# A change to a kernel

A Trainium2 kernel in Tile. Each change is traced through the code before it is run; then its result is given, and at the end why.

## The inputs

From the reference program:

~~~python
D_MODEL = 1024
BATCH = 1
SEQ = 1024
DEPTH = 1
N_HEADS = 8
HEAD_DIM = 64
ATT_WIDTH = N_HEADS * HEAD_DIM
PATTERNS = ((128, 1), (512, 4), (2048, 16))
SSM_GROUPS = 16
SSM_GROUP_CH = 16
SSM_WIDTH = SSM_GROUPS * SSM_GROUP_CH
SSM_STATE = 64
D_FF = 2048
CONV_W = 3
IN_WIDTH = 3 * ATT_WIDTH + SSM_WIDTH + 2 * D_MODEL
EPS = 1e-6
NEG_INF = -1e30
kernel_name = "gated_dilated_attn_s5_hybrid_block"
_drawn_inputs = setup_inputs
def setup_inputs(seed: int = 0) -> dict:
    key = jax.random.key(seed)
    ks = jax.random.split(key, 32)
    f32 = jnp.float32
    L, D, G, N, C = DEPTH, D_MODEL, SSM_GROUPS, SSM_STATE, SSM_GROUP_CH
    nrm = lambda k, shape, sc: jax.random.normal(k, shape, f32) * sc
    inp = {}
    inp["x"] = nrm(ks[0], (BATCH, SEQ, D), 1.0)
    inp["c"] = nrm(ks[1], (BATCH, D), 1.0)
    inp["w_ada"] = nrm(ks[2], (L, D, 6 * D), 0.5 * D ** -0.5)
    inp["b_ada"] = nrm(ks[3], (L, 6 * D), 0.02)
    inp["g_mix"] = 1.0 + nrm(ks[4], (L, D), 0.02)
    inp["w_in"] = nrm(ks[5], (L, D, IN_WIDTH), D ** -0.5)
    inp["b_gate"] = nrm(ks[6], (L, 2 * D), 0.02)
    inp["a_re"] = -0.5 + nrm(ks[7], (L, G, N), 0.01)
    inp["a_im"] = jnp.pi * jnp.arange(N, dtype=f32)[None, None, :] + nrm(ks[8], (L, G, N), 0.01)
    inp["log_dt"] = jax.random.uniform(ks[9], (L, G), f32, math.log(1e-3), math.log(1e-1))
    inp["b_re"] = nrm(ks[10], (L, G, N, C), (2 * C) ** -0.5)
    inp["b_im"] = nrm(ks[11], (L, G, N, C), (2 * C) ** -0.5)
    inp["c_re"] = nrm(ks[12], (L, G, C, N), (2 * N) ** -0.5)
    inp["c_im"] = nrm(ks[13], (L, G, C, N), (2 * N) ** -0.5)
    inp["d_skip"] = nrm(ks[14], (L, SSM_WIDTH), 1.0)
    inp["w_glu"] = nrm(ks[15], (L, SSM_WIDTH, SSM_WIDTH), SSM_WIDTH ** -0.5)
    inp["b_glu"] = nrm(ks[16], (L, SSM_WIDTH), 0.02)
    inp["w_proj_att"] = nrm(ks[17], (L, ATT_WIDTH, D), ATT_WIDTH ** -0.5)
    inp["w_proj_ssm"] = nrm(ks[18], (L, SSM_WIDTH, D), SSM_WIDTH ** -0.5)
    inp["w_out"] = nrm(ks[19], (L, D, D), D ** -0.5)
    inp["g_ffn"] = 1.0 + nrm(ks[20], (L, D), 0.02)
    inp["w_up"] = nrm(ks[21], (L, D, 2 * D_FF), D ** -0.5)
    inp["w_conv"] = nrm(ks[22], (L, CONV_W, D_FF), CONV_W ** -0.5)
    inp["b_conv"] = nrm(ks[23], (L, D_FF), 0.02)
    inp["w_down"] = nrm(ks[24], (L, D_FF, D), D_FF ** -0.5)
    inp["g_final"] = 1.0 + nrm(ks[25], (D,), 0.02)
    return inp
def setup_inputs(seed=0):
    import zlib
    import numpy as np
    out = dict(_drawn_inputs(seed))
    spreads = {}
    factors = {'b_ada': 3.139,
     'g_mix': 8.0,
     'b_gate': 8.0,
     'a_re': 64.0,
     'a_im': 64.0,
     'log_dt': 64.0,
     'b_re': 64.0,
     'b_im': 64.0,
     'c_re': 64.0,
     'c_im': 64.0,
     'b_glu': 30.879,
     'g_ffn': 8.0,
     'b_conv': 23.106,
     'g_final': 7.808}
    for name, (base, spread) in spreads.items():
        noise = np.random.default_rng([zlib.crc32(name.encode()), seed]).standard_normal(out[name].shape)
        drawn = base * np.exp(spread * noise) if base else spread * noise
        out[name] = __import__('jax').numpy.asarray(drawn.astype(out[name].dtype))
    for name, factor in factors.items():
        out[name] = (out[name] * factor).astype(out[name].dtype)
    return out
~~~

## The kernel

This version passes the check below. Parts that the changes do not touch are left out, as marked.

~~~python
import math
from contextlib import ExitStack
import numpy as np
import concourse.bass as bass
import concourse.tile as tile
from concourse import mybir
from concourse.masks import make_identity
F32 = mybir.dt.float32
R32 = mybir.dt.float32r
AF = mybir.ActivationFunctionType
OP = mybir.AluOpType
PSUM = bass.MemoryType.PSUM
P = 128
D = 1024
S = 1024
KT = D // P
HF = 512
NH = 8
HD = 64
G = 16
NS = 64
C = 16
T = 8
J = S // T
DFF = 2048
FT = DFF // P
EPS = 1e-6
BIG = 1e30
WARM = 26
DOTS = ((5, 3), (5, 6), (6, 1), (6, 3), (7, 2), (7, 2), (7, 3), (7, 5))
POOL_DOTS = (4,)
STATS = ((7, 0),)
A2PACE, A2AHEAD, A2DELAY = 8.0, 2, 0.0
LEAD, FILL_PACE, SCORE_PACE = 9, 1.55, 1.2
SLOW_PACE, LAST_PACE, SLOW_END = 1.52, 0.5, 60
S5_LAG, S5_Y = 2.0, 2.0
C_BADA, C_GMIX, C_GFFN, C_GFIN, C_BGATE, C_BGLU, C_BCONV, C_WCONV = 0, 48, 56, 64, 72, 88, 90, 106
NCOL = 154
TWO_PI = 2.0 * math.pi
PI_1 = 6.28125
PI_2 = float(np.float32(np.round((TWO_PI - PI_1) * 2 ** 20) / 2 ** 20))
PI_3 = TWO_PI - PI_1 - PI_2
MAGIC = 1.5 * 2.0 ** 23
PI_IN = 3.1415925
class Weights:
    def __init__(self, b, items):
# ... lines 47 to 56 stand in the diff
                break
            self.held[second] = self.nl
            if second:
                t = b.raw2.tile([P, 1024], F32, name="wraw2", tag="wraw2")
            else:
                t = b.raw.tile([P, 1024], F32, name="wraw", tag="wraw")
            b.nc.sync.dma_start(t[:, :cols], ap)
            self.raw[self.nl] = t
            self.nl += 1
    def _split_to(self, n):
        b, nc = self.b, self.b.nc
        while self.ns < min(n, len(self.items)):
            self.finish()
            self._load_to(self.ns + 1)
            cols = self.items[self.ns][1]
            raw = self.raw.pop(self.ns)
            if self.ns >= self.small and ((self.ns - self.small) % 3 == 0 or self.wide + 2 <= self.ns < self.wide + 4 or
                                          self.ns >= len(self.items) - 2):
                w = b.A([P, 2, 1024], R32, "whA")
            else:
                w = b.whl.tile([P, 2, 1024], R32, name="whl", tag="whl")
            self.done[self.ns] = w
            lo = nc.vector if self.small + 1 < self.ns < self.small + KT + 1 else nc.gpsimd
            self.ns += 1
            self.pending = self._parts(w, raw, cols, lo, 256 if self.slow else cols, self.ns)
            if self.slow:
                b.spawn(self.pending)
            else:
                self.finish()
    def _parts(self, w, raw, cols, lo, step, n):
        nc = self.b.nc
        for c in range(0, cols, step):
            cs = slice(c, c + step)
            nc.scalar.activation(w[:, 0, cs], raw[:, cs], AF.Copy)
            lo.tensor_sub(w[:, 1, cs], raw[:, cs], w[:, 0, cs].bitcast(F32))
            if c + step == cols:
                self._load_to(n + 2)
            yield 0.8
    def finish(self):
        if self.pending is not None:
            self.b.drain(self.pending)
            for _ in self.pending:
                pass
            self.pending = None
    def get(self, i):
        self._split_to(i + 1)
        if self.ns == i + 1:
            self.finish()
        return self.done.pop(i)
    def prefetch(self, n):
        self._split_to(n)
class Builder:
    def __init__(self, tc, I, O):
        self.tc, self.nc, self.I, self.O = tc, tc.nc, I, O
        self.clock = 0.0
        self.bg = []
    def unit(self, us):
        self.clock += us
        for t in list(self.bg):
            while t in self.bg and t[1] <= self.clock:
                try:
                    t[1] = self.clock + next(t[0])
                except StopIteration:
                    self.bg.remove(t)
    def spawn(self, gen, delay=0.0):
        self.bg.append([gen, self.clock + delay])
    def drain(self, *gens):
        for t in list(self.bg):
            if not gens or t[0] in gens:
                for _ in t[0]:
                    pass
                self.bg.remove(t)
        if self.bg and not gens:
            self.drain()
    def ps(self, tag):
        return self.psum.tile([P, HF], F32, name="ps_" + tag, tag=tag, bufs={"mm": 2, "s": 2, "t": 2, "o": 2}[tag])
    def A(self, shape, dt, name="pgA"):
        return self.pgA.tile(shape, dt, name=name, tag="A")
    def B(self, shape, dt, name="pgB"):
        return self.pgB.tile(shape, dt, name=name, tag="B")
    def tp(self, dt=F32, shape=None):
        return self.tpp.tile(shape or [P, HF], dt, name="tp", tag="tp")
    def mm3(self, ps, wh, wl, xh, xl, first, last):
        nc = self.nc
        nc.tensor.matmul(ps, wh, xh, start=first, stop=False)
        nc.tensor.matmul(ps, wh, xl, start=False, stop=False)
        nc.tensor.matmul(ps, wl, xh, start=False, stop=last)
    def group(self, ps, w, kt, X, hf, c0=0):
        for k in range(kt):
            xh, xl = X(k, hf)
# ... lines 147 to 152 stand in the diff
def body(tc, I, O, dbg=None):
    b = Builder(tc, I, O)
    nc = tc.nc
    with ExitStack() as ctx:
        ctx.enter_context(tc.manual_schedule())
        cst = ctx.enter_context(tc.tile_pool(name="cst", bufs=1))
        b.whl = ctx.enter_context(tc.tile_pool(name="whl", bufs=2))
        b.pgA = ctx.enter_context(tc.tile_pool(name="pgA", bufs=17))
        b.pgB = ctx.enter_context(tc.tile_pool(name="pgB", bufs=6))
        b.raw = ctx.enter_context(tc.tile_pool(name="raw", bufs=1))
        b.psum = ctx.enter_context(tc.tile_pool(name="psum", bufs=1, space=PSUM))
        b.dram = ctx.enter_context(tc.tile_pool(name="dram", bufs=1, space=bass.MemoryType.DRAM))
        cpage = b.A([P, 2, D], F32, "cpage")
        load_c(b, cpage[:, 0])
        cols = cst.tile([P, NCOL], F32, name="cols")
        nc.sync.dma_start(cols, I["cols"])
        b.cols = cols
        p1 = ExitStack()
        pg1 = p1.enter_context(tc.tile_pool(name="pg1", bufs=1))
        b.tpp = p1.enter_context(tc.tile_pool(name="tp1", bufs=3))
        xs = [b.B([P, S], F32, "xk") if k < 6 else pg1.tile([P, S], F32, name=f"x{k}") for k in range(KT)]
        spar = cst.tile([P, 3, G], F32, name="spar")
        items = []
        for p in range(1, 4):
            items += [(I["wq"][p], 1024), (I["wk"][p], 1024)]
        items += [(I["wus"][1], 1024)]
        i_att = len(items) + 5
        att_order = "g0 g1 g2 p0 p1 p2 g3 p3 g4 p4 g5 p5 g6 p6 g7 p7".split()
        for it in att_order:
            m = int(it[1])
            items += [(I["wga"][m], 1024) if it[0] == "g" else (I["wpa"][m], 512)]
        i_mrg = len(items)
        merge_order = "g0 g1 g2 glu g3 g4 p0 g5 p2 g6 p4 g7 p6".split()
        for it in merge_order:
            items += [(I["wglu"], 512) if it == "glu" else (I["wgs"][int(it[1])], 1024) if it[0] == "g" else
                      (I["wps"][int(it[1]) // 2], 512)]
# ... lines 189 to 202 stand in the diff
        b.nones = cst.tile([P, P], F32, name="nones")
        nc.vector.memset(b.nones, -1.0)
        b.epsc = cst.tile([P, 1], F32, name="epsc")
        nc.vector.memset(b.epsc, EPS)
        mod = cst.tile([P, 48], F32, name="mod")
        gs1 = cst.tile([P, KT], F32, name="gs1")
        gs2 = cst.tile([P, KT], F32, name="gs2")
        mcol = cst.tile([P, 16, 4], F32, name="mcol")
        csil = cpage[:, 1]
        nc.scalar.activation(csil, cpage[:, 0], AF.Silu)
        wps = b.ps("o")
        for _ in range(WARM):
            nc.tensor.matmul(wps[:, :P], b.nones, b.nones, start=True, stop=True)
        halves = [slice(0, HF), slice(HF, S)]
        rr = pg1.tile([P, S], F32, name="rr")
        rows, raws = {}, {}
        def load_row(j):
            if j % 2 == 0:
                page = b.A([P, 2, D], F32, "ada")
                rows[j], rows[j + 1] = page[:, 0], page[:, 1]
            nc.sync.dma_start(rows[j], I["wada"][j * P:(j + 1) * P])
        def load_w(i):
            t = b.raw.tile([P, 1024], F32, name="wraw", tag="wraw") if i % 2 else \
                pg1.tile([P, 1024], F32, name="wvx", tag="wvx")
            src = I["w0"][i] if i < 4 else I["wv"][i - 4]
            for cs in halves if i == 0 else [slice(0, 1024)]:
                nc.sync.dma_start(t[:, cs], src[:, cs])
            raws[i] = t
        def split_w(i):
            raw = raws.pop(i)
            w = b.whl.tile([P, 2, 1024], R32, name="whl", tag="whl") if i in (0, 1, 5) else b.A([P, 2, 1024], R32, "whA")
            for cs in halves if i == 0 else [slice(0, 1024)]:
                nc.scalar.activation(w[:, 0, cs], raw[:, cs], AF.Copy)
                nc.gpsimd.tensor_sub(w[:, 1, cs], raw[:, cs], w[:, 0, cs].bitcast(F32))
                if i == 0:
                    xg_hi(0, [halves[1]] if cs.start == 0 else [])
            return w
        def xg_hi(k, parts):
            if k not in xg:
                xg[k] = b.A([P, 2, S], R32, "xg")
            for hs in parts:
                nc.scalar.activation(xg[k][:, 0, hs], xs[k][:, hs], AF.Copy, scale=gs1[:, k:k + 1])
        def row_dot(j):
            row = rows.pop(j)
            if j in POOL_DOTS:
                nc.gpsimd.tensor_mul(row, row, csil)
                nc.scalar.activation(row, row, AF.Copy, accum_out=mod[:, j:j + 1])
            else:
                ada_dot(nc, mod, j, row, csil)
            if j >= KT:
                nc.vector.tensor_add(mod[:, j:j + 1], mod[:, j:j + 1], cols[:, j:j + 1])
        def load_x(k):
            load_row(KT + k)
            nc.sync.dma_start(xs[k], I["xT"][k])
# ... lines 257 to 260 left out
        nc.sync.dma_start(spar, I["spar"])
        sqp = b.A([P, 2, S], F32, "sq")
        b0 = {k: b.ps(tag) for k, tag in zip(((1, 0), (2, 0), (0, 0), (3, 0), (1, 1), (2, 1), (0, 1)),
                                             ("s", "s", "t", "t", "mm", "mm", "o"))}
        w0, xg = [], {}
        def prep_a(k):
            row_dot(KT + k)
            nc.vector.tensor_scalar(gs1[:, k:k + 1], mod[:, KT + k:KT + k + 1], 1.0, cols[:, C_GMIX + k:C_GMIX + k + 1],
                                    op0=OP.add, op1=OP.mult)
            if k == 0:
                xg_hi(0, halves[:1])
# ... lines 272 to 289 left out
        late = {}
        for fn, at in ((row_dot, DOTS), (stats, STATS)):
# ... lines 292 to 323 left out
        for e in range(2):
            page = b.A([P, 4, HF], F32, "t0")
# ... lines 326 to 379 left out
        def put_v(t):
            if not V:
                V.extend(b.A([P, 8, 2, P], R32, "V") for _ in range(4))
            src = vps[t].rearrange("p (h d) -> p h d", h=8)
# ... lines 384 to 422 left out
        for hf in range(2):
# ... lines 424 to 464 left out
                vps += [b.ps(t) for t in ("mm", "mm", "o", "o")]
# ... lines 466 to 491 left out
                    ps = b.ps("mm")
# ... lines 493 to 498 left out
            ps = b.ps("mm")
# ... lines 500 to 524 left out
                        ps = b.ps("mm")
# ... lines 526 to 532 left out
        W.slow = True
        attention(b, V, QK, Oat, pS, near, far, ident, mcol, fill)
        W.finish()
        W.slow = False
# ... lines 537 to 542 left out
        b.raw2 = ctx.enter_context(tc.tile_pool(name="raw2", bufs=1))
# ... lines 544 to 564 left out
        def gate_ssm(m, wg):
            if m % 2 == 0:
                page = b.A([P, 2, S], F32, "sg")
                sgs[m], sgs[m + 1] = page[:, 0], page[:, 1]
            sig = sgs[m]
            for hf in range(2):
                ps = b.ps("mm")
                b.run(b.group(ps, wg, KT, U, hf))
                nc.scalar.activation(sig[:, hf * HF:(hf + 1) * HF], ps, AF.Sigmoid,
                                     bias=cols[:, C_BGATE + KT + m:C_BGATE + KT + m + 1])
# ... lines 575 to 595 left out
        def gen_ada():
            order = list(range(16, 24)) + list(range(32, 40))
# ... lines 598 to 606 left out
        def add_bias(j0, j1):
            nc.vector.tensor_add(mod[:, j0:j1], mod[:, j0:j1], cols[:, C_BADA + j0:C_BADA + j1])
        def gen_ada2(j0, pace, ahead):
            page = b.A([P, 2, D], F32, "cpage")
            load_c(b, page[:, 0])
            ld = []
            def load():
                ld.append(b.A([P, 2, D], F32, "ada2"))
                wa = I["wada"]
                nc.sync.dma_start(ld[-1], bass.AP(tensor=wa.tensor, offset=wa.offset + (j0 + 2 * len(ld) - 2) * P * D,
                                                  ap=[[D, P], [P * D, 2], [1, D]]))
            for n in range(ahead):
                yield pace / 2
                load()
            yield 6.0
            c2 = silu_of(b, page)
            for n in range(4):
                if len(ld) < min(4, n + 1 + ahead):
                    load()
                for q in range(2):
                    yield pace / 2
                    ada_dot(nc, mod, j0 + 2 * n + q, ld[n][:, q], c2)
            add_bias(j0, j0 + 8)
        for n, it in enumerate(merge_order):
            w = W.get(iw + n)
            if it == "glu":
                b.drain()
                W.prefetch(iw + n + 2)
                s5.glu(w)
                cs = b.B([P, 2, HF], F32, "cs")
                csl = cs.rearrange("p a b -> p (a b)")
                load_c(b, csl)
                for hf in range(2):
                    t = b.tp()
                    nc.scalar.activation(t, cs[:, hf], AF.Sigmoid)
                    nc.vector.tensor_mul(cs[:, hf], cs[:, hf], t)
                b.spawn(gen_ada())
            elif it[0] == "g":
                W.prefetch(iw + n + 2)
                gate_ssm(int(it[1]), w)
            else:
# ... lines 648 to 651 left out
                W.prefetch(iw + n + 2)
                for m in range(2):
                    proj_ssm(int(it[1]) + m, w, m * 256)
                    if n == len(merge_order) - 1:
                        W.prefetch(iw + n + 3)
        b.drain()
        for fn in lows:
            fn()
        add_bias(16, 24)
        add_bias(32, 40)
        nc.vector.scalar_tensor_tensor(gs2, mod[:, 32:40], 1.0, cols[:, C_GFFN:C_GFFN + KT], op0=OP.add, op1=OP.mult)
        p3.close()
        zs.clear()
        u.clear()
        Tm.clear()
        if dbg == "merged":
            for m in range(KT):
                for q in range(2):
                    nc.sync.dma_start(O["dbg"][m, q], merged[m][:, q].bitcast(F32))
            nc.sync.dma_start(O["mod"], mod)
            return
        p5 = ctx.enter_context(tc.tile_pool(name="p5", bufs=3))
# ... lines 674 to 680 stand in the diff
        ga2 = gen_ada2(24, A2PACE, A2AHEAD)
        b.spawn(ga2, A2DELAY)
        def residual(ps, m, hs, gate):
            nc.vector.scalar_tensor_tensor(h[m][:, hs], ps, mod[:, gate + m:gate + m + 1], h[m][:, hs],
                                           op0=OP.mult, op1=OP.add)
            if m == 0:
                nc.scalar.activation(acc[:, hs], h[m][:, hs], AF.Square)
            elif m < KT - 1:
                sq = b.tp()
                nc.scalar.activation(sq, h[m][:, hs], AF.Square)
                nc.gpsimd.tensor_add(acc[:, hs], sq, acc[:, hs])
# ... lines 692 to 711 stand in the diff
                w = W.get(i)
                W.prefetch(i + 3)
                if hf == 0 and m + 2 < KT:
                    load_h(m + 2)
                ps = b.ps("mm" if m % 2 else "s")
# ... lines 717 to 788 stand in the diff
                    for k in range(FT):
                        i = i_dn + hf * 2 * KT + 2 * m + k // 8
                        if k % 8 == 0 and i not in ws:
                            if not tail:
                                ws.clear()
                            ws[i] = W.get(i)
                            W.prefetch(i + 3)
                        w = ws[i]
                        if hf == 0 and m == 0 and k + 3 < FT:
                            split_f(0, k + 3)
                        if hf == 0 and m == KT - 1 and k >= 2:
                            split_f(1, k - 2)
                        d = fs[hf, k // 2][:, k % 2]
                        kk = (k % 8) * P
                        b.mm3(ps, w[:, 0, kk:kk + P], w[:, 1, kk:kk + P], d[:, 0, c0:c1], d[:, 1, c0:c1], k == 0, k == FT - 1)
                        b.unit(0.65 / len(pieces))
                    if hf == 0 and m == KT - 1:
                        split_f(1, FT - 2)
                        split_f(1, FT - 1)
                    residual(ps, m, hs, 40)
                    if m == KT - 1:
                        b.spawn(final(b, h, acc, last[hs.start], hs, cols, O), 1.5 if tail else 5.0)
                del ws, w
                if m < KT - 1:
                    hs = halves[hf]
                    nc.scalar.activation(h[m][:, hs], h[m][:, hs], AF.Copy, scale=cols[:, C_GFIN + m:C_GFIN + m + 1])
        b.drain()
def final(b, h, acc, last, hs, cols, O):
    nc = b.nc
    rms_of(b, acc[:, hs], last)
    yield 0.5
    for m0 in (6, 0, 2, 4):
        out = b.A([P, 2, 256], F32, "out") if hs.start else None
        for m in (m0 + 1, m0):
            o = out[:, m - m0] if hs.start else h[m][:, hs]
            if m == KT - 1:
                nc.vector.scalar_tensor_tensor(o, h[m][:, hs], cols[:, C_GFIN + m:C_GFIN + m + 1], acc[:, hs],
                                               op0=OP.mult, op1=OP.mult)
            else:
                (nc.gpsimd if m in (0, 2, 6) else nc.vector).tensor_mul(o, h[m][:, hs], acc[:, hs])
# ... lines 829 to 834 left out
def rms_of(b, acc, last):
    ps = b.ps("o")[:, :acc.shape[-1]]
    b.nc.tensor.matmul(ps, b.nones, acc, start=True, stop=False)
    b.nc.tensor.matmul(ps, b.nones, last, start=False, stop=True)
    list(rsqrt_of(b, acc, ps))
def rsqrt_of(b, r, ps):
    nc = b.nc
    nc.scalar.activation(r, ps, AF.Abs_reciprocal_sqrt, bias=b.epsc, scale=-1.0 / D)
    t = b.tp()[:, :r.shape[-1]]
    nc.scalar.activation(t, r, AF.Square, scale=math.sqrt(0.5 / D))
    yield
    nc.vector.scalar_tensor_tensor(t, ps, -EPS * D, t, op0=OP.add, op1=OP.mult)
    nc.vector.scalar_tensor_tensor(r, t, 1.5, r, op0=OP.add, op1=OP.mult)
def mod_a(nc, hi, x, t, gs, r, sh):
    nc.vector.scalar_tensor_tensor(t, x, gs, r, op0=OP.mult, op1=OP.mult)
    nc.scalar.activation(hi, t, AF.Identity, bias=sh)
def mod_b(nc, hi, lo, t, sh):
    nc.vector.scalar_tensor_tensor(lo, t, sh, hi.bitcast(F32), op0=OP.add, op1=OP.subtract)
def load_c(b, t):
    c = b.I["c"]
    b.nc.sync.dma_start(t, bass.AP(tensor=c.tensor, offset=c.offset, ap=[[0, P], [1, D]]))
def silu_of(b, page):
# ... lines 857 to 859 left out
def ada_dot(nc, mod, j, a, csil):
    nc.vector.tensor_tensor_reduce(out=a, in0=a, in1=csil, op0=OP.mult, op1=OP.add, scale=1.0, scalar=0.0,
                                   accum_out=mod[:, j:j + 1])
# ... lines 863 to 870 left out
def s5_coefficients(nc, spar, pw, ff, AA, sc):
# ... lines 872 to 887 left out
    a.activation(hh, rr, AF.Sin, scale=0.5)
# ... lines 889 to 910 left out
    for n in (1, 2, 4):
        t0, t1 = sc[:, 0:n], sc[:, 4:4 + n]
        bc = [pw[:, i, n:n + 1].to_broadcast([P, n, G]) for i in range(2)]
# ... lines 914 to 922 left out
def attention(b, V, QK, Oat, pS, near, far, ident, mcol, fill):
# ... lines 924 to 931 left out
    def score(step, job, e, c):
        p, h2, j = job
        i = 2 * j + e
        if e == 0 and c == 0:
            hd = 2 * p + h2
# ... lines 937 to 949 left out
        ps = b.ps("s")
# ... lines 951 to 973 left out
    ops = {}
    def transpose(step, g):
        job, jj = blist[g]
        p, h2, j = job
        sl = st[job]
        tps = b.ps("t")
        o1 = (2 * j + 1) * P
        last = jj == j
        src = [2 * jj * P, o1 + 2 * jj * P]
        src += [o1 + (2 * jj + 1) * P] if last else [(2 * jj + 1) * P, o1 + (2 * jj + 1) * P]
        for n, o in enumerate(src):
            nc.tensor.transpose(tps[:, n * P:(n + 1) * P], sl[:, o:o + P], ident)
        w = len(src) * P
        pt = b.B([P, 2, HF], R32, "PT")
        nc.scalar.activation(pt[:, 0, :w], tps[:, :w], AF.Copy)
        later.setdefault(step + 1, []).insert(
            0, lambda: nc.vector.tensor_sub(pt[:, 1, :w], tps[:, :w], pt[:, 0, :w].bitcast(F32)))
        PT[g] = pt
    def pv(g):
# ... lines 993 to 998 left out
        last = jj == j
# ... lines 1000 to 1022 left out
        for fn in later.pop(g, []):
# ... lines 1024 to 1048 left out
class S5:
    def __init__(self, b, I, pw, ff, AA, ident, usd, pool, zs, cols):
        self.b, self.I, self.pw, self.ff, self.AA, self.ident, self.usd = b, I, pw, ff, AA, ident, usd
        self.pool, self.zs, self.cols = pool, zs, cols
        self.z, self.yd = {}, {}
    def chain(self, coeff):
        b, nc, I = self.b, self.b.nc, self.I
        v = nc.vector
        pw, ff, AA = self.pw, self.ff, self.AA
        bc = b.B([P, 4, G, C], F32, "bcraw")
# ... lines 1059 to 1082 left out
        def load_u8():
            for q in range(2):
                for t in range(T):
                    src = self.usd[q][:, t].rearrange("(g c) j -> c g j", c=C)
# ... lines 1087 to 1135 left out
        L, TP = {}, {}
# ... lines 1137 to 1142 left out
        def scan(q):
            gs = slice(8 * q, 8 * q + 8)
            for l, j0, cnt in sweep:
                d = 1 << l
                dst = L[q][:, :, j0::2 * d][:, :, :cnt]
                src = L[q][:, :, j0 - d::2 * d][:, :, :cnt]
# ... lines 1149 to 1192 left out
    def gelu(self, q):
# ... lines 1194 to 1204 left out
        w = b.B([P, S], F32, "gw")
        v.tensor_mul(w, ybf, ybf)
        v.tensor_scalar(w, w, 0.044715, 1.0, op0=OP.mult, op1=OP.add)
        v.tensor_mul(w, w, ybf)
        nc.scalar.activation(w, w, AF.Sigmoid, scale=2.0 * math.sqrt(2.0 / math.pi))
        v.tensor_mul(zf, ybf, w)
        zh = b.B([P, S], R32, "zh")
        zl = b.B([P, S], R32, "zl")
        zt = z.rearrange("p t j -> p j t")
        nc.scalar.activation(zh.rearrange("p (j t) -> p j t", t=T), zt, AF.Copy)
# ... lines 1215 to 1217 left out
    def glu(self, w):
        b, nc = self.b, self.b.nc
        X = lambda k, hf: (self.z[k][1][:, hf * HF:(hf + 1) * HF], self.z[k][2][:, hf * HF:(hf + 1) * HF])
        for m in range(2):
            pg = b.B if m == 0 else b.C
            oh = pg([P, S], R32, "zsh")
            ol = pg([P, S], R32, "zsl")
            for hf in range(2):
                ps = b.ps("mm")
                b.run(b.group(ps, w, 2, X, hf, c0=m * 256))
                sg = b.tp()
                nc.scalar.activation(sg, ps, AF.Sigmoid, bias=self.cols[:, C_BGLU + m:C_BGLU + m + 1])
                s3 = sg.rearrange("p (j t) -> p j t", t=T)
                nc.vector.tensor_mul(s3, s3, self.z[m][0].rearrange("p t j -> p j t")[:, hf * 64:(hf + 1) * 64])
                hs = slice(hf * HF, (hf + 1) * HF)
                nc.scalar.activation(oh[:, hs], sg, AF.Copy)
                nc.vector.tensor_sub(ol[:, hs], sg, oh[:, hs].bitcast(F32))
            self.zs[m, 0], self.zs[m, 1] = oh, ol
def pack_w(w, kt=None):
    K, Mc = w.shape
    return np.ascontiguousarray(w.reshape(K // P, P, Mc // P, P).transpose(2, 1, 0, 3).reshape(Mc // P, P, K))
def colpack(v):
    return v.reshape(-1, P).T
def bias_table():
    p = np.arange(P)[:, None]
    d = p - np.arange(S)[None] + (S - P)
    mult = (d <= 128).astype(np.int64) + ((d % 4 == 0) & (d <= 512)) + ((d % 16 == 0) & (d <= 2048))
    ok = (d >= 0) & (mult > 0)
    lm = np.log(np.maximum(mult, 1).astype(np.float64))
    out = np.empty((NH, P, S), np.float32)
# ... lines 1248 to 1250 left out
def layout(x, c, w_ada, b_ada, g_mix, w_in, b_gate, a_re, a_im, log_dt, b_re, b_im, c_re, c_im, d_skip,
           w_glu, b_glu, w_proj_att, w_proj_ssm, w_out, g_ffn, w_up, w_conv, b_conv, w_down, g_final):
    A = np.ascontiguousarray
    a = {}
    a["xT"] = A(x[0].T).reshape(KT, P, S)
    a["c"] = c
    a["wada"] = A(w_ada[0].T)
    win = w_in[0]
    aw = NH * HD
    w0 = np.concatenate([win[:, :P], win[:, aw:aw + P], win[:, 3 * aw:3 * aw + G * C]], axis=1)
    a["w0"] = A(w0.reshape(4, 2, P, 4 * P).transpose(0, 2, 1, 3)).reshape(4, P, 8 * P)
    a["wq"] = pack_w(win[:, :aw])
    a["wk"] = pack_w(win[:, aw:2 * aw])
    a["wv"] = A(win[:, 2 * aw:3 * aw].reshape(4, 2, P, aw).transpose(0, 2, 1, 3)).reshape(4, P, 2 * aw)
    a["wus"] = pack_w(win[:, 3 * aw:3 * aw + G * C])
    a["wga"] = pack_w(win[:, 3 * aw + G * C:3 * aw + G * C + D])
    a["wgs"] = pack_w(win[:, 3 * aw + G * C + D:])
    a["wpa"] = pack_w(w_proj_att[0])
    a["wps"] = A(pack_w(w_proj_ssm[0]).reshape(4, 2, P, 2 * P).transpose(0, 2, 1, 3)).reshape(4, P, 4 * P)
# ... lines 1270 to 1276 stand in the diff
    ld = np.broadcast_to(log_dt[0][:, None], (G, NS))
    a["spar"] = A(np.stack([st(a_re[0]), st(a_im[0]), st(ld)], axis=1))
    br, bi, cr, ci = (b_re[0].transpose(1, 0, 2), b_im[0].transpose(1, 0, 2),
                      c_re[0].transpose(2, 0, 1), c_im[0].transpose(2, 0, 1))
    a["sbc"] = A(np.stack([np.concatenate(v) for v in ((br, bi), (cr, ci), (ci, cr), (bi, br))], axis=1))
    a["dsk"] = A(d_skip[0].reshape(G, C).T)
    a["bt"] = bias_table()
    return a
def kernel(**inputs):
    import concourse.bacc as bacc
    from concourse.bass_utils import run_bass_kernel_spmd
    arrays = layout(**{k: np.asarray(v) for k, v in inputs.items()})
    nc = bacc.Bacc("TRN2", target_bir_lowering=False, num_devices=1)
    I = {k: nc.dram_tensor("in_" + k, v.shape, mybir.dt.from_np(v.dtype), kind="ExternalInput").ap()
         for k, v in arrays.items()}
    O = {"outT": nc.dram_tensor("outT", (KT, P, S), F32, kind="ExternalOutput").ap()}
    with tile.TileContext(nc) as tc:
        body(tc, I, O)
    nc.finalize()
    r = run_bass_kernel_spmd(nc, [{"in_" + k: v for k, v in arrays.items()}], core_ids=[0])
    return np.ascontiguousarray(r.results[0]["outT"].reshape(D, S).T)[None]
~~~

## The check

Each version is built for the chip and then run in the instruction-level simulator with its race detector on. The run must end, and the outputs must be finite and agree with the reference within bounds. A version can fail by a data race, a semaphore race, a deadlock, NaN or inf, wrong values, a read of memory that it has not written, or a refusal by the build. The simulator fills memory that was never written with NaN and refuses most reads of bytes that still belong to an earlier tile. Tile gives a tile its slot at its first write; tiles of one tag take their slots in the order in which the code first writes them, while other ready work may be reordered; a deadlock over slots is found when the kernel is built. The race detector takes semaphore waits and drains, with what follows from them, as order. Queue order serves between TensorE's matmuls and transposes, except in the row-tile case below; on another engine it does not order a compute instruction's write after an earlier compute instruction's read, whatever the distance. It also counts as data races, when nothing orders them, two engines on one PSUM bank and 32-partition quadrant, reads included; two matmuls from different row tiles of one tiling mode into one bank and quadrant; and two Pool instructions in which different Q7 cores both read or both write the same 16 partitions, the cores being counted from each operand's start partition. A wait on an engine's compute instruction covers its earlier compute instructions. Most reads of SBUF or PSUM bytes last written under another tensor's name are refused, padding included.

## Change 1, to the kernel above

~~~diff
--- before.py
+++ after.py
@@ -47,10 +47,10 @@
         self.b, self.items = b, items
         self.raw, self.done, self.nl, self.ns = {}, {}, 0, 0
         self.slow, self.pending, self.held, self.second = False, None, {}, 0
-        self.wide = len(items)
+        self.wide = self.limit = len(items)
     def _load_to(self, n):
         b = self.b
-        while self.nl < min(n, len(self.items)):
+        while self.nl < min(n, self.limit):
             ap, cols = self.items[self.nl]
             second = self.nl % 2 == 1 and self.nl >= self.second
             if self.held.get(second, -1) >= self.ns:
@@ -147,6 +147,12 @@
             self.mm3(ps, w[:, 0, c0 + k * P:c0 + (k + 1) * P], w[:, 1, c0 + k * P:c0 + (k + 1) * P],
                      xh, xl, k == 0, k == kt - 1)
             yield 0.65
+    def part(self, ps, w, x, first, last, c0=0):
+        for k in range(KT // 2):
+            xh, xl = x(k)
+            ws = slice(c0 + k * P, c0 + (k + 1) * P)
+            self.mm3(ps, w[:, 0, ws], w[:, 1, ws], xh, xl, first and k == 0, last and k == KT // 2 - 1)
+            self.unit(0.65)
     def run(self, gen):
         for us in gen:
             self.unit(us)
@@ -189,14 +195,13 @@
         i_out = len(items)
         items += [(I["wout"][m], 1024) for _ in range(2) for m in range(KT)]
         i_up = len(items)
-        for m in range(FT):
-            items += [(I["wup"][m], 1024), (I["wup"][FT + m], 1024)]
+        items += [(I["wup"][j], 1024) for j in (0, FT // 2, FT, FT + FT // 2)]
         i_dn = len(items)
         for _ in range(2):
             for m in range(KT):
                 items += [(I["wdn"][m][:, :1024], 1024), (I["wdn"][m][:, 1024:], 1024)]
         W = Weights(b, items)
-        W.wide, W.small = i_up, i_out
+        W.wide, W.small, W.limit = i_up, i_out, i_dn
         W.second = i_att
         ident = cst.tile([P, P], F32, name="ident")
         make_identity(nc, ident)
@@ -674,7 +679,18 @@
         b.tpp = ctx.enter_context(tc.tile_pool(name="tp5", bufs=4))
         b.E = lambda shape, dt, name: p5.tile(shape, dt, name=name, tag="E")
         acc = b.E([P, S], F32, "acc2")
-        u2 = [None] * KT
+        X, ops = {}, {}
+        def op_new(name):
+            ops[name] = [b.A([P, 2, 2, HF], R32, "op") for _ in range(2)]
+        def op(name):
+            t = ops[name]
+            return lambda k: (t[k // 2][:, k % 2, 0], t[k // 2][:, k % 2, 1])
+        def op_hi(name, k, src):
+            nc.scalar.activation(op(name)(k)[0], src, AF.Copy)
+        def op_lo(name, k, src, eng):
+            hi, lo = op(name)(k)
+            eng.tensor_sub(lo, src, hi.bitcast(F32))
+        hd = [b.dram.tile([P, S], F32, name=f"hd{k}") for k in range(KT)]
         def M(k, hf):
             return merged[k][:, 0, hf * HF:(hf + 1) * HF], merged[k][:, 1, hf * HF:(hf + 1) * HF]
         last = {}
@@ -692,20 +708,73 @@
             else:
                 last[hs.start] = b.tp()[:, :hs.stop - hs.start]
                 nc.scalar.activation(last[hs.start], h[m][:, hs], AF.Square)
-        def gen_u2(hf):
-            hs = slice(hf * HF, (hf + 1) * HF)
+        def norm2(k, hf, x):
+            hs = halves[hf]
+            nc.vector.scalar_tensor_tensor(x, h[k][:, hs], gs2[:, k:k + 1], acc[:, hs], op0=OP.mult, op1=OP.mult)
+            nc.scalar.activation(x, x, AF.Identity, bias=mod[:, 24 + k:25 + k])
+        def gen_u2a():
+            hs = halves[0]
             rms_of(b, acc[:, hs], last[hs.start])
             yield 0.5
-            ts = {}
-            for k in range(KT + 1):
-                if k < KT:
-                    if u2[k] is None:
-                        u2[k] = b.A([P, 2, S], R32, "u2")
-                    ts[k] = b.tp()
-                    mod_a(nc, u2[k][:, 0, hs], h[k][:, hs], ts[k], gs2[:, k:k + 1], acc[:, hs], mod[:, 24 + k:25 + k])
+            for q in range(2):
+                X[q, 0] = b.A([P, 4, HF], F32, "x")
+                op_new(f"{q + 1}1")
+            for n in range(KT + 1):
+                if n < KT:
+                    q, k = n // 4, n % 4
+                    norm2(n, 0, X[q, 0][:, k])
+                    op_hi(f"{q + 1}1", k, X[q, 0][:, k])
+                if n > 0:
+                    q, k = (n - 1) // 4, (n - 1) % 4
+                    op_lo(f"{q + 1}1", k, X[q, 0][:, k], nc.vector)
+                yield 3.0
+        def gen_u2b():
+            v = nc.vector
+            hs = halves[1]
+            rms_of(b, acc[:, hs], last[hs.start])
+            yield 0.5
+            for q in range(2):
+                X[q, 1] = b.A([P, 4, HF], F32, "x")
+            op_new("T1")
+            op_new("22")
+            x11, x12, x21, x22 = [[X[q, e][:, k] for k in range(4)] for q in range(2) for e in range(2)]
+            for k in range(5):
+                if k < 4:
+                    for n, x in ((k, x12[k]), (k + 4, x22[k])):
+                        norm2(n, 1, x)
+                        nc.sync.dma_start(hd[n], h[n])
                 if k > 0:
-                    mod_b(nc, u2[k - 1][:, 0, hs], u2[k - 1][:, 1, hs], ts[k - 1], mod[:, 23 + k:24 + k])
-                yield 1.3 if hf else 3.0
+                    n = k - 1
+                    v.tensor_sub(x11[n], x12[n], x11[n])
+                    op_hi("22", n, x22[n])
+                    op_hi("T1", n, x11[n])
+                    op_lo("22", n, x22[n], nc.gpsimd)
+                    op_lo("T1", n, x11[n], nc.vector)
+                yield 2.6
+            op_new("T2")
+            for k in range(4):
+                v.tensor_sub(x12[k], x22[k], x12[k])
+                v.tensor_sub(x22[k], x22[k], x11[k])
+                v.tensor_sub(x21[k], x21[k], x22[k])
+                op_hi("T2", k, x22[k])
+                op_lo("T2", k, x22[k], nc.gpsimd)
+                yield 2.6
+            for name, x in (("T3", x12), ("T4", x21)):
+                op_new(name)
+                for k in range(4):
+                    op_hi(name, k, x[k])
+                    op_lo(name, k, x[k], nc.gpsimd)
+                    yield 1.3
+        def gen_ada1(j0, pace):
+            page = b.A([P, 2, D], F32, "ada1")
+            load_c(b, page[:, 0])
+            yield 6.0
+            nc.scalar.activation(page[:, 0], page[:, 0], AF.Silu)
+            for j in range(j0, j0 + 8):
+                nc.sync.dma_start(page[:, 1], I["wada"][j * P:(j + 1) * P])
+                yield pace
+                ada_dot(nc, mod, j, page[:, 1], page[:, 0])
+            add_bias(j0, j0 + 8)
         for hf in range(2):
             for m in range(KT):
                 i = i_out + hf * KT + m
@@ -717,72 +786,192 @@
                 b.run(b.group(ps, w, KT, M, hf))
                 residual(ps, m, halves[hf], 16)
             b.drain(ga2)
-            b.spawn(gen_u2(hf), 4.0 if hf else 7.5)
-        f = []
-        edge = cst.tile([P, 4, 2], F32, name="edge")
-        def X2(k, hf):
-            return u2[k][:, 0, hf * HF:(hf + 1) * HF], u2[k][:, 1, hf * HF:(hf + 1) * HF]
-        def conv_gate(m, hf, pa, pv):
+            if hf == 0:
+                ga2 = gen_ada1(40, 4.2)
+                b.spawn(ga2)
+            b.spawn(gen_u2b() if hf else gen_u2a(), 4.0 if hf else 7.5)
+        edge = cst.tile([P, 2, 2], F32, name="edge")
+        page = {}
+        spilled = range(5)
+        fd = [b.dram.tile([P, 2, S], F32, name=f"fd{r}") for r in spilled]
+        lag = []
+        def settle():
+            for fn in lag:
+                fn()
+            lag.clear()
+        def block(r, kind, e, hf, src):
+            m = r + e * FT // 2
+            c = page[r][:, e, halves[hf]]
+            if kind == 1:
+                nc.vector.tensor_mul(c, src, c)
+                return
             wc = [cols[:, C_WCONV + j * FT + m:C_WCONV + j * FT + m + 1] for j in range(3)]
-            bc = cols[:, C_BCONV + m:C_BCONV + m + 1]
-            c0 = b.tp()
-            nc.scalar.activation(c0, pa, AF.Identity, bias=bc, scale=wc[0])
-            e = edge[:, m % 4]
+            def late(c):
+                for j in (1, 2):
+                    nc.vector.scalar_tensor_tensor(c[:, :j], edge[:, e, 2 - j:], wc[j], c[:, :j], op0=OP.mult, op1=OP.add)
+            def act(c):
+                lag.append(lambda: nc.scalar.activation(c, c, AF.Silu))
+            nc.scalar.activation(c, src, AF.Identity, bias=cols[:, C_BCONV + m:C_BCONV + m + 1], scale=wc[0])
             if hf == 0:
-                nc.scalar.activation(e, pa[:, HF - 2:HF], AF.Copy)
+                nc.scalar.activation(edge[:, e], src[:, HF - 2:HF], AF.Copy)
             for j in (1, 2):
-                nc.vector.scalar_tensor_tensor(c0[:, j:], pa[:, :HF - j], wc[j], c0[:, j:], op0=OP.mult, op1=OP.add)
-                if hf == 1:
-                    nc.vector.scalar_tensor_tensor(c0[:, :j], e[:, 2 - j:], wc[j], c0[:, :j], op0=OP.mult, op1=OP.add)
-            nc.scalar.activation(c0, c0, AF.Silu)
-            nc.vector.tensor_mul(f[m // 2][:, m % 2, hf * HF:(hf + 1) * HF], pv, c0)
-        def up(m, hf, wa, wv_):
-            pa = b.ps("mm")
-            b.run(b.group(pa, wa, KT, X2, hf))
-            pv = b.ps("s")
-            b.run(b.group(pv, wv_, KT, X2, hf))
-            conv_gate(m, hf, pa, pv)
-        fs = {}
+                nc.vector.scalar_tensor_tensor(c[:, j:], src[:, :HF - j], wc[j], c[:, j:], op0=OP.mult, op1=OP.add)
+            if hf == 0:
+                act(c)
+                if e == 1 and r > 0:
+                    c = page[r][:, e, halves[1]]
+                    late(c)
+                    act(c)
+            elif e == 0 or r == 0:
+                late(c)
+                act(c)
+        def spill(r):
+            if r in spilled:
+                nc.sync.dma_start(fd[r], page[r])
+        NP = FT - 2
+        raws, half, scr = {}, {}, {}
+        count = [0]
+        def load_pair(n):
+            r, kind = 1 + n // 2, n % 2
+            raws[n] = [pool.tile([P, 1024], F32, name=tag, tag=tag) for pool, tag in ((b.raw, "wraw"), (b.raw2, "wraw2"))]
+            for e in range(2):
+                nc.sync.dma_start(raws[n][e], I["wup"][kind * FT + r + e * FT // 2])
+        def prep(n, name):
+            a11, a12, a21, a22 = [raws[n][e][:, q * HF:(q + 1) * HF] for e in range(2) for q in range(2)]
+            v = nc.vector
+            if name == "s2":
+                scr[n] = b.whl.tile([P, 4, HF], F32, name="scr", tag="whl")
+                v.tensor_add(scr[n][:, 0], a21, a22)
+                v.tensor_sub(scr[n][:, 1], scr[n][:, 0], a11)
+            elif name == "s3":
+                v.tensor_sub(scr[n][:, 2], a11, a21)
+            elif name == "s4":
+                v.tensor_sub(scr[n][:, 3], a12, scr[n][:, 1])
+            src = {"a11": a11, "a12": a12, "a22": a22}.get(name)
+            if src is None:
+                src = scr[n][:, int(name[1]) - 1]
+            w = (b.B if count[0] % 8 < 6 else b.E)([P, 2, HF], R32, "half")
+            count[0] += 1
+            nc.scalar.activation(w[:, 0], src, AF.Copy)
+            nc.gpsimd.tensor_sub(w[:, 1], src, w[:, 0].bitcast(F32))
+            half[n, name] = w
+            if name == "s4" and n + 1 < NP:
+                load_pair(n + 1)
+        early = {-8: [(load_pair, (0,))]}
+        for n in range(NP):
+            for name, at in zip(("a11", "a12", "s2", "s3", "s1", "a22", "s4"), (-3, -2, -2, -1, -1, 0, 1)):
+                early.setdefault(7 * n + at, []).append((prep, (n, name)))
+        def tick(p):
+            settle()
+            for q in sorted(k for k in early if k <= p):
+                for fn, a in early.pop(q):
+                    fn(*a)
+        ws = [W.get(i_up), W.get(i_up + 1)]
+        page[0] = b.A([P, 2, S], F32, "f")
+        W.prefetch(i_up + 4)
+        firsts = []
+        for kind in range(2):
+            if kind:
+                ws += [W.get(i_up + 2), W.get(i_up + 3)]
+            for e in range(2):
+                j = 2 * kind + e
+                ps = b.ps("mm")
+                settle()
+                b.part(ps, ws[j], op("11"), True, True)
+                firsts.append(b.tp())
+                nc.scalar.activation(firsts[j], ps, AF.Copy)
+                ps = b.ps("s")
+                settle()
+                b.part(ps, ws[j], op("21"), True, True, HF)
+                t = b.tp()
+                nc.vector.tensor_add(t, ps, firsts[j])
+                block(0, kind, e, 0, t)
+        for kind in range(2):
+            for e in range(2):
+                j = 2 * kind + e
+                tick(2 * j - 8)
+                ps = b.ps("t")
+                b.part(ps, ws[j], op("T1"), True, False)
+                tick(2 * j - 7)
+                b.part(ps, ws[j], op("22"), False, True, HF)
+                nc.vector.tensor_add(firsts[j], ps, firsts[j])
+                block(0, kind, e, 1, firsts[j])
+        spill(0)
+        del ws, firsts
+        fr, fs = {}, {}
+        order = [5, 6, 0, 1, 2, 3, 4, 7]
+        def load_f(hf, q):
+            t = b.A([P, 2, 2, HF], F32, "fr")
+            for r in range(2 * q, min(2 * q + 2, len(spilled))):
+                nc.sync.dma_start(t[:, r % 2], fd[r][:, :, halves[hf]])
+                fr[hf, r] = t[:, r % 2]
         def split_f(hf, k):
             if k % 2 == 0:
                 fs[hf, k // 2] = b.A([P, 2, 2, HF], R32, "fs")
             d = fs[hf, k // 2][:, k % 2]
-            src = f[k // 2][:, k % 2, hf * HF:(hf + 1) * HF]
+            r, e = order[k // 2], k % 2
+            src = fr[hf, r][:, e] if r in spilled else page[r][:, e, halves[hf]]
             nc.scalar.activation(d[:, 0], src, AF.Copy)
             nc.vector.tensor_sub(d[:, 1], src, d[:, 0].bitcast(F32))
-        f += [b.A([P, 2, S], F32, "f")]
-        ws = [W.get(i_up), W.get(i_up + 1)]
-        W.prefetch(i_up + 4)
-        up(0, 0, *ws)
-        ws += [W.get(i_up + 2), W.get(i_up + 3)]
-        up(1, 0, *ws[2:])
-        for m in range(2):
-            up(m, 1, ws[2 * m], ws[2 * m + 1])
-            ws[2 * m] = ws[2 * m + 1] = None
-            W.prefetch(i_up + 6)
-        b.spawn(gen_ada2(40, 12.0, 2), 12.0)
-        for m in range(2, FT):
-            i = i_up + 2 * m
-            if m % 2 == 0:
-                f.append(b.A([P, 2, S], F32, "f"))
-            wa = W.get(i)
-            wv_ = W.get(i + 1)
-            W.prefetch(i + 3)
-            for hf in range(2):
-                if m == FT - 1 and hf == 1:
-                    split_f(0, 0)
-                    split_f(0, 1)
-                up(m, hf, wa, wv_)
-            W.prefetch(i + 4)
+        def reload_h(m):
+            h[m] = b.B([P, S], F32, "h") if m < 6 else b.E([P, S], F32, "h")
+            nc.sync.dma_start(h[m], hd[m])
+        def next_weights():
+            W.limit = len(items)
+            W.prefetch(i_dn + 2)
+        end = 7 * NP
+        for p, fn, a in ((-6, next_weights, ()), (-5, load_f, (0, 0)), (-4, load_f, (0, 1)), (-3, load_f, (0, 2)),
+                         (-2, reload_h, (0,)), (-2, reload_h, (1,)), (-1, split_f, (0, 0)), (-1, split_f, (0, 1)),
+                         (0, split_f, (0, 2))):
+            early.setdefault(end + p, []).append((fn, a))
+        prods = {"M1": ("a11", "11"), "M2": ("a12", "21"), "M6": ("s2", "T2"), "M7": ("s3", "T3"), "M5": ("s1", "T1"),
+                 "M4": ("a22", "T4"), "M3": ("s4", "22")}
+        for n in range(NP):
+            r, kind = 1 + n // 2, n % 2
+            for q, (name, (a, o)) in enumerate(prods.items()):
+                tick(7 * n + q)
+                ps = b.ps("mst"[q % 3].replace("m", "mm"))
+                b.part(ps, half.pop((n, a)), op(o), True, True)
+                if name == "M1":
+                    t = b.tp()
+                    nc.scalar.activation(t, ps, AF.Copy)
+                elif name == "M2":
+                    if kind == 0:
+                        page[r] = b.A([P, 2, S], F32, "f")
+                    c11 = b.tp()
+                    nc.vector.tensor_add(c11, ps, t)
+                    block(r, kind, 0, 0, c11)
+                elif name == "M6":
+                    nc.vector.tensor_add(t, ps, t)
+                elif name == "M7":
+                    u3 = b.tp()
+                    nc.vector.tensor_add(u3, ps, t)
+                elif name == "M5":
+                    c22 = b.tp()
+                    nc.vector.tensor_add(c22, ps, u3)
+                    nc.vector.tensor_add(t, ps, t)
+                    block(r, kind, 1, 1, c22)
+                elif name == "M4":
+                    nc.vector.tensor_add(u3, ps, u3)
+                    block(r, kind, 1, 0, u3)
+                else:
+                    nc.vector.tensor_add(t, ps, t)
+                    block(r, kind, 0, 1, t)
+                    if kind:
+                        spill(r)
+        tick(end)
+        settle()
+        assert not early and not half
         b.drain()
-        u2 = None
-        for k in range(2, 3):
-            split_f(0, k)
         for hf in range(2):
             for m in range(KT):
                 tail = hf == 1 and m == KT - 1
                 pieces = [slice(HF, HF + 256), slice(HF + 256, S)] if tail else [halves[hf]]
                 ws = {}
+                if hf == 0 and m + 2 < KT:
+                    reload_h(m + 2)
+                if hf == 0 and 2 <= m < 5:
+                    load_f(1, m - 2)
                 for hs in pieces:
                     c0, c1 = hs.start - hf * HF, hs.stop - hf * HF
                     ps = b.ps("mm" if m % 2 else "s")[:, :c1 - c0]
@@ -1270,7 +1459,8 @@
     a["wglu"] = A(pack_w(w_glu[0]).transpose(1, 0, 2)).reshape(P, 512)
     a["wout"] = pack_w(w_out[0])
     a["wup"] = pack_w(w_up[0])
-    a["wdn"] = pack_w(w_down[0])
+    rounds = [5, 6, 0, 1, 2, 3, 4, 7]
+    a["wdn"] = pack_w(w_down[0].reshape(2, FT // 2, P, D)[:, rounds].transpose(1, 0, 2, 3).reshape(DFF, D))
     a["cols"] = A(np.concatenate([colpack(v) for v in (b_ada[0], g_mix[0], g_ffn[0], g_final, b_gate[0], b_glu[0],
                                                        b_conv[0], w_conv[0].reshape(-1))], axis=1))
     st = lambda v: np.tile(v.T, (2, 1))
~~~

### Trace

1. Hunks in order.
- `Weights`: new `limit` caps `_load_to`; tags wraw and wraw2.
- `part`: four K tiles into one PSUM tile, with its own `first`/`last`.
- Items: 4 `wup` rows in place of 32; `W.limit = i_dn`.
- `u2` goes; `X` and `ops` (tag A, 17 slots of 8 KiB) and DRAM `hd` come.
- `gen_u2` becomes `norm2`, `gen_u2a`, `gen_u2b`, `gen_ada1` (A, tp, PSUM "o").
- The up projection becomes round 0 plus `NP` = 14 seven-product rounds (tags A, mm, s, t, tp, B, E, whl, wraw, wraw2), with spills to `fd`.
- `split_f` reads through `order`; `h` is reloaded; `wdn` is permuted in `layout`.

2. `limit`. `W.prefetch(i+3)` at the last output weight reaches i_up+2, and `W.prefetch(i_up + 4)` reaches i_dn, so `self.raw.pop(self.ns)` always finds a loaded tile. `next_weights` sets `W.limit = len(items)` before any i_dn prefetch. Closed there.

3. Is the seven-product algebra right? In `prep`, s1 = a21+a22, s2 = s1-a11, s3 = a11-a21, s4 = a12-s2. In `gen_u2b`, x11 becomes T1 = x12-x11, x12 becomes T3 = x22-x12, x22 becomes T2 = x22-T1, and x21 becomes x21-T2, which is the negated T4. Then M1+M2 gives C11; `t` = M1+M6; `u3` = t+M7; C22 = u3+M5; C21 = u3+M4 with the sign already inside T4; C12 = t+M5+M3. All four agree with Winograd's form. Round 0, half 1: A11·T1 + A12·X22 + firsts (A11·X11) = A11·X12 + A12·X22. Correct.

4. Row order: `order = [5, 6, 0, 1, 2, 3, 4, 7]` equals `rounds`, and k//2 picks r while k%2 picks e. The reshape (2, 8, P, D) transposed to (8, 2, ...) gives exactly r then e. Correct.

5. Are the ops written before they are read? `gen_u2a` runs about 7.5 + 0.5 + 27 = 35 units, inside the 8·5.2 = 41.6 units of hf 1. `gen_u2b` first fires at 4.55 (steps of 0.65), its k loop at 5.2, 7.8, 10.4, 13.0, 15.6. The first loop of round 0 is 8 parts of 2.6, ending at 20.8, and T1 and 22 are read only afterwards. Closed.

6. Tag A, 17 slots. When T2 is first written (18.2): page f 1, up weights in A 2 (`self.wide + 2 <= self.ns < self.wide + 4`), X 4, ops 11, 21, T1, 22 make 8, T2 2: 17. T3 at 28.6 takes the slots of x11 and x22, last read in the T2 loop. T4's first page at 33.8 takes that of x12. Its second is written at 36.4, where the j = 2 parts have just finished with one A weight. It just fits. Later: 14 op pages and pages 5, 6, 7 make 17, with 0 to 4 spilled. At tick 92 op "11" has had its last read. No overflow found.

7. B and E. `half` takes six B of eight and two E. The pools are 6 and 3, and `acc` keeps one E. `h` has its last read in the `hd` DMA and `norm2`. The reload comes from `hd`. At most eight halves are needed. Closed.

8. Tag tp. The pool is `tile_pool(name="tp5", bufs=4)`, and no printed line after it replaces `b.tpp`. Main rounds use `t`, `c11`, `u3`, `c22`: four tiles, the next `t` following the death of the old ones. That fits.

9. Is round 0 as small? Its first loop, for j = 0 to 3, runs `firsts.append(b.tp())`, `nc.scalar.activation(firsts[j], ps, AF.Copy)`, then `t = b.tp()` and `nc.vector.tensor_add(t, ps, firsts[j])`.
- j = 0: firsts[0], t; `last[512]` and the rsqrt temporary come and go around here, four at most.
- j = 1: firsts[0..1] and t, three.
- j = 2: firsts[0..2] and t, four. That t dies at `block`'s `tensor_mul(c, src, c)`.
- j = 3: firsts[3] takes the fourth slot. The new `t` needs a fifth.

10. Can any of the four be free by then? Each firsts[j] is read again in the next loop: `nc.vector.tensor_add(firsts[j], ps, firsts[j])` and `block(0, kind, e, 1, firsts[j])`. So none is released before the second loop. The earliest release is that of firsts[0], after the two-tap vector reads of its `block` call. Those stand behind the `t` of j = 3 on the same VectorE stream, as written.

11. Could the order be changed to escape it? The body enters `tc.manual_schedule()`, and the code paces its emission by hand with `unit` and `spawn`, so the written order is the one the engines get. Then VectorE stops at the write of the fifth tile, which waits for a release by VectorE instructions behind it: a cycle. A scheduler that moved the add on firsts[0] and the two-tap vector reads of its `block` call ahead would escape, since none of them depends on the `t` of j = 3. The printed lines do not show such freedom under manual scheduling.

12. Remaining places. PSUM: "mm", "s", "t", "o" are two tiles each, eight banks. The groups of round 0 in "t" run `first` on T1 and `last` on 22 in one tile with no other group between in that bank, which keeps the rule of the Trainium skill's PSUM page that two groups open at once in one bank and quadrant cannot both use `first_mm`. GpSimd subtractions read only SBUF (`src` is X or raw or scr), in keeping with that page's rule that GpSimd cannot touch PSUM. `edge[:, e]` is written at hf 0 before `late` reads it in both the e = 0 and e = 1 paths: M2 precedes M3, and M5's block leaves `late` to M4. `scr` shares whl with weights; scr[13] is last read by s4, queued ahead of `next_weights` at tick 92. These close.

13. Weighing: the algebra, layout and A slots hold. The one fault is step 9: five live tp tiles over four slots in round 0, found when slots are assigned at build time. The forecast is a slot deadlock; the only escape is reordering of the VectorE stream.

Verdict before the run: it deadlocks (chance of passing: 14 in 100).

### Result

The version deadlocked.

~~~text
DeadlockException: Deadlock detected!
Tile tp_6016 (needed by I-6017, InstTensorTensor from kernel.py::887) is waiting for a slot of tag 'tp' (without tag= or offset=, a tile's tag is its name) of pool 'tp5' (bufs=4); all of that tag's slots are held by tp_5842, tp_5897, tp_5954, tp_6001.
Tile ps_t_6109 (needed by I-6110, InstMatmult from kernel.py::141) is waiting for a slot of tag 't' of pool 'psum' (bufs=2); all of that tag's slots are held by ps_t_6023, ps_t_6067.
If the tiles on a line above must be live at the same time, raise bufs= for their tag or give some of them another tag.
  line 1483, in kernel: with tile.TileContext(nc) as tc:
~~~

## Trying a fix

Step 9 found this fault. tp_5842, tp_5897, tp_5954 and tp_6001 are the four `firsts`; tp_6016 is the fifth tile, `t` at j = 3. The message's second line follows: ps_t_6023 and ps_t_6067 wait for the `firsts` adds behind I-6017.

~~~diff
--- before.py
+++ after.py
@@ -884,7 +884,6 @@
                 settle()
                 b.part(ps, ws[j], op("21"), True, True, HF)
-                t = b.tp()
-                nc.vector.tensor_add(t, ps, firsts[j])
-                block(0, kind, e, 0, t)
+                nc.vector.tensor_add(ps, ps, firsts[j])
+                block(0, kind, e, 0, ps)
         for kind in range(2):
             for e in range(2):
~~~

The sum stays in its own "s" tile, so round 0 holds only four tp tiles in its second loop and no space is added. Each VectorE instruction still has one PSUM input, with fp32 writes, and the kernel before the change read PSUM in its convolution too. The two "s" banks are held longer, but each is released by readers already written. The main risk is a second fault in the tight A slots, the left-out lines or the bounds. Chance of passing: 71 in 100.

The patched version passed the check.

The run confirms step 9: with the sum kept in its "s" tile, the version builds and passes, though it was not run on a chip. The patch cures the fault and keeps the seven-product rounds. It gives up the early release of the "s" bank, which now stays held through `block`, where ScalarE and VectorE take turns on it for kind 0 and VectorE alone reads it for kind 1. The second loop's four `firsts` still fill tag tp with no slot to spare.

## Why change 1 failed

The rule that decides the case is that a slot stays held until its tile's last access; it comes from the code and the message. A list filled in one loop and finished in another holds its tiles across both. Before the change no tp tile of the up projection outlived its `conv_gate` call: `c0` was taken and consumed there, and the products were read straight from PSUM.

On a chip. The build stops while the instructions are being ordered, so no program exists and nothing reaches a chip.

The trace in hindsight. Steps 9 and 10 decided it, and both hold: three `firsts` and one `t` at j = 2, then `firsts[3]` and a fifth tile, against bufs=4.

Step 11 rested partly on a guess, that under `tc.manual_schedule()` "the written order is the one the engines get"; the message fits that guess, since no reordering freed a slot. Step 12 did not mention that the "t" banks would stall as well, a consequence of the same cycle.

The A-slot plan of step 6 was not reached to its end in the failing build. The patched version leaves that plan unchanged and passes, so the plan fits, as do the four tp tiles of step 8. The trace named no second fault, and the run showed none.

To carry over. When a change keeps temporaries in a list across a loop so that a later loop can finish them, count at the fullest point, here the last trip, the held tiles plus every further tile of that tag against `bufs`, and check whether the first release stands behind the blocked write, on the same engine as here or through a chain of waits.
